# A change to a kernel

A Trainium2 kernel in raw Bass. Each change is traced through the code before it is run; then its result is given, and at the end why.

## The inputs

From the reference program:

~~~python
D_MODEL = 1024
BATCH = 1
SEQ = 128
DEPTH = 2
DEC_BATCH = 1
DEC_SEQ = 512
PAST_LEN = 128
GRID_W = 64
N_BRANCH = 4
BRANCH_W = 256
CONV_W = 3
GQA_HEADS = 4
GQA_KV_HEADS = 2
GQA_GROUP = GQA_HEADS // GQA_KV_HEADS
GQA_HEAD_DIM = 64
RET_HEADS = 4
RET_KEY_DIM = 64
RET_VAL_DIM = 64
RET_CHUNK = 128
DIFF_HEADS = 4
DIFF_HEAD_DIM = 32
Q_BLOCK = 128
ROPE_THETA = 10000.0
EPS = 1e-6
GQA_Q_W = GQA_HEADS * GQA_HEAD_DIM
GQA_KV_W = GQA_KV_HEADS * GQA_HEAD_DIM
RET_QK_W = RET_HEADS * RET_KEY_DIM
RET_V_W = RET_HEADS * RET_VAL_DIM
DIFF_QK_W = DIFF_HEADS * 2 * DIFF_HEAD_DIM
DIFF_V_W = DIFF_HEADS * 2 * DIFF_HEAD_DIM
IN_WIDTHS = (
    BRANCH_W, BRANCH_W, BRANCH_W, BRANCH_W,
    GQA_Q_W, GQA_KV_W, GQA_KV_W, BRANCH_W,
    RET_QK_W, RET_QK_W, RET_V_W, BRANCH_W,
    DIFF_QK_W, DIFF_QK_W, DIFF_V_W, BRANCH_W,
)
IN_W = sum(IN_WIDTHS)
kernel_name = "hybrid_prefix_diffusion_step"
~~~

The reference program's inputs, by name, type and shape:

~~~text
x_prompt: float32 [1, 128, 1024]
x_sample: float32 [1, 512, 1024]
cache_gqa_k: float32 [1, 2, 128, 2, 64]
cache_gqa_v: float32 [1, 2, 128, 2, 64]
cache_diff_k: float32 [1, 2, 128, 4, 2, 32]
cache_diff_v: float32 [1, 2, 128, 4, 64]
state_ret: float32 [1, 2, 2, 4, 64, 64]
c: float32 [1, 1024]
c_ctx: float32 [1024]
w_ada: float32 [2, 1024, 3072]
b_ada: float32 [2, 3072]
norm_gain: float32 [2, 1024]
w_in: float32 [2, 1024, 3840]
conv_w: float32 [2, 3, 256]
gqa_q_gain: float32 [2, 64]
gqa_k_gain: float32 [2, 64]
ret_decay: float32 [2, 2, 4]
diff_lambda: float32 [2, 4, 32]
diff_norm_gain: float32 [2, 64]
w_branch: float32 [2, 4, 256, 1024]
w_mgate: float32 [2, 1024, 4096]
w_out: float32 [2, 1024, 1024]
final_gain: float32 [1024]
~~~

## The kernel

This version passes the check below. Parts that the changes do not touch are left out, as marked.

~~~python
import math
from contextlib import ExitStack
import concourse.bass as bass
import concourse.mybir as mybir
from concourse.alu_op_type import AluOpType as ALU
ACT = mybir.ActivationFunctionType
AX = mybir.AxisListType
F32 = mybir.dt.float32
F32R = mybir.dt.float32r
P = 128
DM = 1024
KT = DM // P
DEPTH = 2
NT = 5
TOK = NT * P
HALF = TOK // 2
GRID_W = 64
RAW = 2
EARLY = 6
EARLY_SLOTS = [2, 3, 4, 5, 1]
CW = 256
WK = KT + 2
EPS = 1e-6
KEYS = 5 * P
CTX_KEYS = 5
O_SCALE = 2.0 ** -30
LAMBDA_INIT = [0.8 - 0.6 * math.exp(-0.3 * l) for l in range(DEPTH)]
A_BG, A_CG, A_IN, A_GATE = 0, 256, 512, 768
B_Q, B_KV, B_GATE = 1024, 1280, 1536
C_Q, C_K, C_V, C_GATE = 1792, 2048, 2304, 2560
D_Q, D_K, D_V, D_GATE = 2816, 3072, 3328, 3584
R_GAIN, R_BADA, R_CONV, R_CTX, R_C, R_END = 0, 16, 64, 76, 84, 92
C_ID, C_ONE, C_RF, C_GF, C_RB, C_GB, C_POS, C_HALF, C_END = 0, 128, 256, 384, 512, 640, 768, 772, 780
ROPE_B, ROPE_D = 4 * 2 * 64, 4 * 2 * 32
class Step:
    def __init__(self, kind, l=0, br="", t=0, h=0, n=0, kt=0, what="", part=0, comps=(), src="", col=0, branch=None,
                 c=0, blk=0, half=0, j=0, pi=0, dest="", b=0, k=0, q=0, of=None):
        self.of = of
        self.kind, self.l, self.br, self.t, self.h, self.n, self.kt = kind, l, br, t, h, n, kt
        self.what, self.part, self.comps, self.src, self.col, self.branch = what, part, comps, src, col, branch
        self.c, self.blk, self.half, self.j, self.pi, self.dest, self.b, self.k, self.q = c, blk, half, j, pi, dest, b, k, q
def spread(main, side):
    out, at = [], 0
    for i, m in enumerate(main):
        out += m
        upto = (i + 1) * len(side) // len(main)
        for s in side[at:upto]:
            out += s
        at = upto
    return out
def staged(rows):
    n = max(g for g, _, _ in rows) + 1
    out = [[] for _ in range(n)]
    for g, _, steps in sorted(rows, key=lambda r: (r[0], r[1])):
        out[g] += steps
    return out
def key_groups(l, br):
    rows = []
    for i, kt in enumerate([0, CTX_KEYS, 1, 2, 3, 4]):
        rows.append((i, 5, [Step("cat", l=l, br=br, what="k", kt=kt)]))
        rows.append((i + 1, 0, [Step("turn", l=l, br=br, what="k", kt=kt)]))
    return staged(rows)
# ... lines 63 to 114 left out
def make_plan():
    plan = []
    n_chunk = [0]
    def chunk(l, src, col, branch=None):
        c = Step("load", l=l, n=n_chunk[0], src=src, col=col, branch=branch)
        n_chunk[0] += 1
        return c
    def pieces(c):
        return [Step("split", l=c.l, n=c.n, part=i, of=c) for i in range(4 if c.branch is None else 5)]
    order = [0, 4, 1, 5, 2, 6, 3, 7]
    early = [Step("asplit", l=0, c=c, q=1) for c in order]
    later = [(l, g, kh) for l, g in ((0, 4), (0, 5), (1, 0), (1, 1), (1, 2), (1, 3), (1, 4), (1, 5)) for kh in range(2)]
    for l in range(DEPTH):
        phases = []
        def ysplits(br):
            return [Step("ysplit", l=l, br=br, half=h) for h in range(2)]
        def tok(src, col, dest):
            c = chunk(l, src, col)
            return c, [[Step("ztok", l=l, n=c.n, t=t, dest=dest)] for t in range(NT)]
# ... lines 134 to 148 left out
        def feat(col, dest):
            c = chunk(l, "w_in", col)
            return c, [[Step("zfeat", l=l, n=c.n, blk=b, half=h, dest=dest)] for b in range(2) for h in range(2)]
        def gates(i, pi, q):
            c = chunk(l, "w_mgate", i * DM + q * CW, branch=i)
            return c, [[Step("gate", l=l, n=c.n, blk=b, half=h),
                        Step("branch", l=l, n=c.n, blk=b, half=h, j=2 * q + b, pi=pi)]
                       for b in range(2) for h in range(2)]
        p1 = wide("w_in", (D_K, "dk"), (D_Q, "dq"), 0) if l else [tok("w_in", D_K, "dk"), tok("w_in", D_Q, "dq")]
# ... lines 158 to 167 left out
        def units(ch):
            out = []
            for c, us in ch:
                for k, u in enumerate(us):
                    out += [[("chunk", c, 2, 1)] * (k == 0) + [Step("pass", l=l, n=c.n, q=0, of=u[0])], [Step("pass", l=l, n=c.n, q=1, of=u[0])], u]
            return out
        def pair(two):
            (ck, _), (cq, _) = two
            k, q = units(two[:1]), units(two[1:])
            k[0][0], q[0] = ("chunk", ck, 1, 1), q[0][1:]
            q[9] = [("chunk", cq, 1, 1)] + q[9]
            kt, qt = ([sum(x[3 * t:3 * t + 3], []) for t in range(NT)] for x in (k, q))
            out = [kt[0]]
            for t in range(NT - 1):
                out += [kt[t + 1], qt[t]]
            return out + [qt[NT - 1]]
        body = []
        flat = lambda groups: [s for g in groups for s in g]
        if l == 0:
            def quarter(j):
                return [Step("adat", l=0, c=order[2 * j + 1]), Step("scales", l=0, part=j), Step("hquarter", l=0, part=j)]
            for i, c in enumerate(order):
                body += [p1[0][0]] * (i == 6) + [early[i]]
                body += [Step("hstat", l=0, t=i - 1)] * (i in (1, 2)) + [Step("xscale", l=0, t=i - 2)] * (i in (2, 3))
                body += [Step("hturn", l=0, t=0)] * (i == 3)
                if i % 2:
                    body += [Step("adat", l=0, c=order[i - 1])]
                elif i:
                    body += quarter(i // 2 - 1)
                if i == 7:
                    first = pieces(p1[0][0])
                    for piece in first:
                        piece.k = 1
                    body += first + [Step("lowpart", of=first[p]) for p in (0, 1)]
                body += [Step("hearly", l=0, t=1)] * (i == 4)
                body += [Step("ada", l=0, c=c, of=early[i])]
            body += [Step("xfirst", l=0, t=t) for t in (2, 3, 4)] + [*quarter(3), Step("lowpart", of=first[2]), Step("lowpart", of=first[3]), Step("hturn", l=0, t=1), Step("hstat", l=0, t=2), Step("xscale", l=0, t=2)]
        if l == 0:
            for i, unit in enumerate(pair(p1)):
                body += unit
                if i in (1, 3, 5):
                    t = 2 + i // 2
                    body += [Step("hturn", l=l, t=t)] + [Step("hstat", l=l, t=t + 1), Step("xscale", l=l, t=t + 1)] * (t + 1 < NT)
        else:
            for i in range(NT + 1):
                body += flat(p1[3 * i:3 * i + 3])
                if i < 3:
                    body += [Step("xscale", l=l, t=4)] * (i == 1) + [Step("hturn", l=l, t=2 + i)]
        body += [Step("decays")] * (l == 0)
        u = units(pa)
# ... lines 218 to 237 left out
        for i, t, part in ((0, NT - 2, 1), (1, NT - 1, 0), (5, NT - 1, 1)):
# ... lines 239 to 303 left out
def number(plan):
# ... lines 305 to 307 left out
    raw_total = [0] * EARLY
    chunk_used, first_piece = {}, {}
    pieces_of, es_turn, head_to, qslot_sc, last_big = {}, {}, {}, {}, {}
    raws, comb_of, v_tiles, z_tiles = {}, {}, {}, {}
    for s in plan:
        k = s.kind
        s.before = dict(n)
        if k in ("load", "asplit"):
            s.slot = EARLY_SLOTS[n["asplit"] % 5] if s.q == 1 else n["raw"] % RAW
            s.last = raws.get(s.slot)
            raws[s.slot] = s
            raw_total[s.slot] += 32 if k == "load" and s.branch is not None else 16
            s.raw_target = raw_total[s.slot]
            n["raw"] += s.q != 1
            if k == "asplit":
                s.a = n["asplit"]
                n["asplit"] += 1
        if k == "split":
            s.rows = (2 * s.part, 2 * s.part + 2)
            s.used = chunk_used.get(s.n - 2)
            n["pieces"] += 1
# ... lines 329 to 380 left out
        if k == "branch":
            s.tg = n["tg"] - 1
            if s.pi == 0:
                n["mod"] = n["tg"]
        if k in ("turn", "pt", "hturn", "rturn") and not (k == "turn" and s.br == "B" and s.what == "q"):
            s.tp = n["tp"]
            s.tp_h = n["hturn"]
            n["tp"] += 1
        if k == "hturn":
            n["hturn"] += 1
        if k in ("pv", "oturn", "yturn", "delta", "rout", "adat") or (k == "turn" and s.br == "B" and s.what == "q"):
            s.to = n["to"]
            n["to"] += 1
        if k in ("map", "rscore"):
            s.sc = n["sc"]
            s.sc_exp, s.sc_sm = n["exps"], n["rscore"]
            n["sc"] += 1
            if k == "map":
                s.map = n["maps"]
# ... lines 400 to 483 left out
        if s.kind in ("hstat", "ystat"):
# ... lines 485 to 488 left out
def build(nc, t_in, t_out, x_mid, gate_rows):
    plan = make_plan()
    ctx = ExitStack()
    with ctx:
        def sb(name, shape, dt=F32):
            return ctx.enter_context(nc.sbuf_tensor(name, shape, dt))
        def bank(name, cols=512):
            return ctx.enter_context(nc.psum_tensor(name, [P, cols], F32))
        def sem(name):
            return ctx.enter_context(nc.semaphore(name))
# ... lines 499 to 520 left out
        cst = sb("cst", [P, 256])
# ... lines 522 to 546 left out
        ident, ones = cst[:, 0:P], cst[:, P:2 * P]
        E, PT, CAT = 0, 4 * TOK, 6 * TOK
        catb = work[:, CAT:CAT + 1024]
        x_res = [za[:, 0:2, :].rearrange("p a b -> p (a b)"), za[:, 2:4, :].rearrange("p a b -> p (a b)"),
                 zv[:, 0:4, :].rearrange("p a b -> p (a b)"), work[:, E:E + 1024],
                 work[:, E + 1024:E + 2048]]
# ... lines 553 to 555 left out
        x_scaled = lambda l, t: mflat[:, (t % 2) * DM:(t % 2 + 1) * DM] if l else x_res[t]
        def raw_slot(i):
            return w_raw[:, i, 0:KT, :] if i < RAW else early_raw[:, i - RAW, :, :] if i < 5 else mflat[:, 0:KT * CW].rearrange("p (k n) -> p k n", k=KT)
        def ada_half(s):
            return raw_slot(s.slot).rearrange("p (a b) n -> p a (b n)", b=2)
        def raw_rows(s):
            a, b = s.rows
            return raw_slot(s.of.slot)[:, a:b, :] if b <= KT else w_raw[:, s.of.slot, a:b, :]
# ... lines 564 to 578 left out
        G = [bank("G0"), bank("G1")]
        BK = bank("BK")
        S = bank("S", 1024)
        TP = bank("TP", 1024)
        TO = bank("TO")
        raw_in = [sem(f"raw_in{i}") for i in range(EARLY)]
        small_in = sem("small_in")
        tables_in, cols_ready, tanh_done, cond_ready = sem("tables_in"), sem("cols_ready"), sem("tanh_done"), sem("cond_ready")
        ada_used, ada_added = sem("ada_used"), sem("ada_added")
# ... lines 588 to 590 left out
        x_in, xr_in = [sem(f"x_in{t}") for t in range(NT)], sem("xr_in")
        state_in, gain_in = sem("state_in"), sem("gain_in")
        hi_done, lo_done = sem("hi_done"), sem("lo_done")
        big_done, big_evac, out_evac = sem("big_done"), sem("big_evac"), sem("out_evac")
        bk_done, bk_evac, tg_used = sem("bk_done"), sem("bk_evac"), sem("tg_used")
        tp_done, tp_evac, h_half = sem("tp_done"), sem("tp_evac"), sem("h_half")
# ... lines 597 to 601 left out
        hh_done, hl_done = sem("hh_done"), sem("hl_done")
        hq_act, hq_dve, hq_hi = sem("hq_act"), sem("hq_dve"), sem("hq_hi")
        y_ready, yh_done, yl_done = sem("y_ready"), sem("yh_done"), sem("yl_done")
        mh_done, ml_done = sem("mh_done"), sem("ml_done")
        onorm_done = sem("onorm_done")
        kdec_done, qdec_done, scan_done = sem("kdec_done"), sem("qdec_done"), sem("scan_done")
        gate_out, gate_in = sem("gate_out"), sem("gate_in")
        x_added, x_new, stored, cache_out = sem("x_added"), sem("x_new"), [sem(f"stored{t}") for t in range(NT)], sem("cache_out")
        y_stored = sem("y_stored")
        dve_step, act_step = sem("dve_step"), sem("act_step")
        setup_act, setup_dve, setup_pe, mod_done = sem("setup_act"), sem("setup_dve"), sem("setup_pe"), sem("mod_done")
        vec_done = sem("vec_done")
        x_tile = lambda l, t: (x_mid[t * P:(t + 1) * P, :] if l else
                               t_in["x_prompt"][0] if t == 0 else t_in["x_sample"][0, (t - 1) * P:t * P, :])
        y_tile = lambda t: t_out["y_prompt"][0] if t == 0 else t_out["y_sample"][0, (t - 1) * P:t * P, :]
        x_mid_tile = lambda t: x_mid[t * P:(t + 1) * P, :]
        vec_index = {}
        for s in plan:
            if s.kind == "vec" and s.part == 1 and (s.br, s.t) != ("D", 0):
                vec_index[(s.l, s.br, s.t)] = len(vec_index) + 1
        on_index, yt_index = {}, {}
        for s in plan:
            if s.kind == "onorm" and s.part == 1:
                on_index[(s.l, s.br, s.t)] = len(on_index) + 1
            if s.kind == "yturn":
                yt_index[(s.l, s.br, s.t)] = len(yt_index) + 1
        def raw_chunk(s):
            w = t_in["w_ada" if s.kind == "asplit" else s.src][s.l]
            col = s.c * CW if s.kind == "asplit" else s.col
            return w[:, col:col + CW].rearrange("(k p) c -> p k c", p=P)
        block = ctx.enter_context(nc.Block())
        @block.sync
        def _(sp):
            sp.dma_start(table[R_CTX:R_C, :], t_in["c_ctx"].rearrange("(r c) -> r c", c=P)).then_inc(tables_in, 16)
            sp.dma_start(table[R_C:R_END, :], t_in["c"].rearrange("b (r c) -> (b r) c", c=P)).then_inc(tables_in, 16)
            sp.dma_start(cst[:, :], t_in["consts"][:, 0:256]).then_inc(tables_in, 16)
            sp.dma_start(table[R_GAIN:R_BADA, :], t_in["norm_gain"].rearrange("l (r c) -> (l r) c", c=P)).then_inc(tables_in, 16)
            sp.dma_start(table[R_BADA:R_CONV, :], t_in["b_ada"].rearrange("l (r c) -> (l r) c", c=P)).then_inc(tables_in, 16)
            sp.dma_start(table[R_CONV:R_CTX, :], t_in["conv_w"].rearrange("l k (r c) -> (l k r) c", c=P)).then_inc(tables_in, 16)
            sp.dma_start(small[:, :], t_in["consts"][:, C_HALF:C_END]).then_inc(small_in, 16)
            for s in plan:
                if s.kind in ("load", "asplit"):
                    if s.last and s.last.kind == "load":
                        sp.wait_ge(lo_done, s.last.last_piece)
                    elif s.last and s.last.q == 1:
                        sp.wait_ge(ada_used, s.last.a + 1)
                    elif s.last:
                        sp.wait_ge(ada_added, s.last.last_use)
                    if s.kind == "asplit" and s.q == 0:
                        sp.dma_start(ada_half(s), t_in["w_ada"][s.l][4 * P * s.half:4 * P * (s.half + 1), 512 * s.c:512 * s.c + 512]
                                     .rearrange("(k p) c -> p k c", p=P)).then_inc(raw_in[s.slot], 16)
                        continue
                    sp.dma_start(raw_slot(s.slot), raw_chunk(s)).then_inc(raw_in[s.slot], 16)
                    if s.kind == "load" and s.branch is not None:
                        q = (s.col % DM)
                        sp.dma_start(w_raw[:, s.slot, KT:WK, :],
                                     t_in["w_branch"][s.l, s.branch][:, q:q + CW].rearrange("(k p) c -> p k c", p=P)
                                     ).then_inc(raw_in[s.slot], 16)
                    if s.kind == "load" and s.n == 1:
                        sp.dma_start(shape_c, t_in["consts"][:, C_RF:C_HALF]).then_inc(consts_in, 16)
                        sp.dma_start(lg[:, :, :, :].rearrange("p l a h -> p (l a h)"),
                                      t_in["ret_decay"].rearrange("l a h -> (l a h)").partition_broadcast(P)).then_inc(params_in, 16)
                        sp.dma_start(rb[:, 0:256], t_in["diff_lambda"].rearrange("l a d -> (l a d)").partition_broadcast(P)).then_inc(params_in, 16)
                        sp.dma_start(qk_gain[:, :, 0, :], t_in["gqa_q_gain"].partition_broadcast(P)).then_inc(params_in, 16)
                        sp.dma_start(qk_gain[:, :, 1, :], t_in["gqa_k_gain"].partition_broadcast(P)).then_inc(params_in, 16)
                        sp.dma_start(d_gain[:, :, :], t_in["diff_norm_gain"].partition_broadcast(P)).then_inc(params_in, 16)
                        sp.dma_start(rope_b[:, :, :, :], t_in["rope_b"].rearrange("p (t a n) -> p t a n", t=4, a=2)).then_inc(consts_in, 16)
                        sp.dma_start(rope_d[:, :, :, :], t_in["rope_d"].rearrange("p (t a n) -> p t a n", t=4, a=2)).then_inc(consts_in, 16)
                if s.kind == "ynorm":
                    sp.wait_ge(x_new, 2 * s.t + s.part + 1)
                    half = slice(512 * s.part, 512 * s.part + 512)
                    sp.dma_start(y_tile(s.t)[:, half], x_res[s.t][:, half]).then_inc(y_stored, 16)
            sp.wait_ge(y_stored, 32 * NT)
        @block.gpsimd
        def _(pool):
            for t in range(2):
                pool.dma_start(x_res[t], x_tile(0, t)).then_inc(x_in[t], 16)
            pool.wait_ge(small_in, 16)
            for s in plan:
                if s.kind == "xfirst":
                    pool.wait_ge(ada_used, s.before["ada"])
                    pool.dma_start(x_res[s.t], x_tile(0, s.t)).then_inc(x_in[s.t], 16)
                if s.kind == "hstat":
                    if s.t == (0 if s.l else 2):
                        if s.l > 0:
                            pool.wait_ge(to_done, s.before["to"])
                        pool.dma_start(kc[:, :], t_in["cache_diff_k"][0, s.l].rearrange("t h c d -> t (h c d)")).then_inc(cache_in, 16)
                        pool.dma_start(zv[:, NT, :], t_in["cache_diff_v"][0, s.l].rearrange("t h d -> t (h d)")).then_inc(cache_in, 16)
                if s.kind == "ztok" and s.t == 0:
                    if s.dest in ("dk", "dv"):
                        pool.wait_ge(big_evac, s.before["big_act"] + 1)
# ... lines 693 to 703 left out
                    if s.dest == "ck":
                        pool.wait_ge(tp_done, s.before["tp"])
                        pool.wait_ge(to_done, s.before["to"])
                        for d, (c, p0) in enumerate([(0, 0), (3, 64)]):
# ... lines 708 to 725 left out
                if s.kind == "gate_out":
                    pool.wait_ge(to_evac, s.before["to"])
                    pool.wait_ge(as_evac, s.before["adas"])
                    pool.wait_ge(tp_evac, s.before["tp"])
                    pool.wait_ge(cache_out, 16 * 6 * (s.l + 1))
                    for c in range(2):
                        pool.dma_start(gate_rows[s.l, c].rearrange("(k p) -> p k", p=P), mod[:, s.l, 2 * KT:3 * KT, c],
                                       allow_slow_non_contiguous=True).then_inc(gate_out, 16)
                if s.kind == "xload":
                    pool.wait_ge(big_done, s.before["big"])
                    if s.l > 0:
                        pool.wait_ge(stored[s.t], 16 * s.l)
                    pool.dma_start(x_res[s.t], x_tile(s.l, s.t)).then_inc(xr_in, 16)
                if s.kind == "gate_in":
                    pool.wait_ge(big_done, s.before["big"])
                    pool.wait_ge(gate_out, 32 * (s.l + 1))
                    pool.dma_start(gate_bc[:, s.c, :], gate_rows[s.l, s.c].partition_broadcast(P)).then_inc(gate_in, 16)
# ... lines 743 to 749 left out
                if s.kind == "xout":
                    pool.wait_ge(x_added, s.before["out"])
                    pool.dma_start(x_mid_tile(s.t), x_res[s.t]).then_inc(stored[s.t], 16)
            for t in range(NT):
                pool.wait_ge(stored[t], 16 * (DEPTH - 1))
# ... lines 755 to 770 left out
        def cat_source(s):
            if s.what == "k":
                return kc[:, :] if s.kt == 0 else za[:, 0 if s.kt == CTX_KEYS else s.kt, 256:512]
            return za[:, s.t, 128 * s.part:128 * s.part + 128] if s.br == "D" else za[:, s.t, 0:256]
        def cat_tile(s):
            return s.t if s.what == "q" else 0 if s.kt == CTX_KEYS else s.kt
        def e_slot(i):
            return work[:, E + i * TOK:E + (i + 1) * TOK]
        def p_slot(m):
            at = (PT, PT + TOK, E + 2 * TOK, E + 3 * TOK)[m.p_slot] + m.p_at
            return work[:, at:at + (P if m.t == 0 else TOK)]
        def y_source(br):
            return merged[:, 2:4, :] if br == "A" else gy[:, :, :]
        A_SLOT = {"bg": 0, "cg": 2, "in": 4, "agate": 6}
        @block.scalar
        def _(act):
            steps = [0]
            def after(ins):
                steps[0] += 1
                ins.then_inc(act_step, 1)
                act.wait_ge(act_step, steps[0])
            act.wait_ge(cols_ready, 1)
            nc.scalar.activation(tanh_c, cols[:, R_CTX:R_END], ACT.Tanh, scale=0.5).then_inc(tanh_done, 1)
            for s in plan:
# ... lines 795 to 805 left out
                            nc.scalar.activation(dq[:, s.l, :, d], lg[:, s.l, d, :], ACT.Exp, scale=pos[:, d:d + 1])
                            nc.scalar.activation(dk[:, s.l, :, d], lg[:, s.l, d, :], ACT.Exp, scale=pos[:, 2 + d:3 + d])
                            nc.scalar.activation(cd[64 * d:64 * d + 64, s.l, :], lg[64 * d:64 * d + 64, s.l, d, :], ACT.Exp, scale=float(P))
                    if i >= 2:
                        act.wait_ge(mask_done, i - 1)
                    for d in range(2):
                        nc.scalar.activation(decay[:, P * (2 * (i % 2) + d):P * (2 * (i % 2) + d + 1)],
                                             rel[:, 2 * d, :], ACT.Exp, scale=lg[:, s.l, d, s.h:s.h + 1]).then_inc(mask_exp, 1)
                if k == "split":
                    act.wait_ge(raw_in[s.of.slot], s.of.raw_target)
                    if s.n >= 2:
                        for done, count in zip((big_done, bk_done), s.used):
                            if count:
                                act.wait_ge(done, count)
                    a, b = s.rows
                    nc.scalar.activation(w_hi[:, s.n % 2, a:b, :], raw_rows(s), ACT.Copy).then_inc(hi_done, 1)
                elif k == "hstat":
                    if s.l == 0:
                        act.wait_ge(x_in[s.t], 16)
                        if s.t:
                            act.wait_ge(sq_done, s.t)
                        nc.scalar.activation(squares, x_res[s.t], ACT.Square, accum_out=ssum[:, s.t:s.t + 1]).then_inc(sq_done, 1)
                elif k == "square":
                    act.wait_ge(x_added, s.of.before["out"] + 1)
                    act.wait_ge(yl_done, s.before["ysplit"])
                    act.wait_ge(sq_done, NT + s.before["square"])
# ... lines 832 to 834 left out
                elif k == "hquarter":
# ... lines 836 to 838 left out
                    nc.scalar.activation(hf[0][:, 2 * j * P:(2 * j + 1) * P], TP[:, j * P:(j + 1) * P], ACT.Identity,
                                         scale=gs[:, 2 * j, 0:1], bias=mod[:, 0, 2 * j, 0:1]).then_inc(tp_evac if j == 3 else hq_act, 1)
                    if j == 3:
                        act.wait_ge(tp_evac, 1)
                        act.wait_ge(h_half, 1)
                    else:
# ... lines 845 to 848 left out
                elif k == "hturn" and (s.l, s.t) != (0, 0):
                    act.wait_ge(mod_done, s.l + 4)
                    act.wait_ge(tp_done, s.tp + 1)
                    done = s.l * NT + s.t
                    if done >= 2:
                        act.wait_ge(hl_done, done - 1)
                    if s.l > 0:
                        act.wait_ge(ml_done, NT * s.l)
                    c = 0 if s.t == 0 else 1
                    turned = S if (s.l, s.t) == (0, 1) else TP
                    for kt in range(4):
                        ins = nc.scalar.activation(hf[s.t % 2][:, kt * P:(kt + 1) * P], turned[:, kt * P:(kt + 1) * P], ACT.Identity,
                                                   scale=gs[:, kt, c:c + 1], bias=mod[:, s.l, kt, c:c + 1])
                    ins.then_inc(tp_evac, 1)
                    act.wait_ge(tp_evac, s.tp + 1)
                    act.wait_ge(h_half, done + 1)
                    if s.big0:
                        act.wait_ge(big_done, s.big0)
                    nc.scalar.activation(h_hi[:, :, s.t * P:(s.t + 1) * P], hf[s.t % 2].rearrange("p (k n) -> p k n", k=KT),
                                         ACT.Copy).then_inc(hh_done, 1)
                elif k in ("ztok", "zfeat", "gate"):
                    g = G[s.bank]
                    if k == "ztok" and s.first:
                        if s.dest in ("bkv", "ck"):
                            act.wait_ge(to_done, s.before["to"])
                            act.wait_ge(cat_lo, s.before["cat"])
                            act.wait_ge(cache_out, 16 * (6 * s.l + (2 if s.dest == "bkv" else 4)))
                    if k == "ztok" and s.dest in ("dk", "dq", "dv"):
                        if s.l > 0:
                            act.wait_ge(stored[2 if s.dest == "dv" else min(s.t // 2, 1)], 16 * s.l)
# ... lines 879 to 882 left out
                    if k == "gate" or s.dest in ("gate", "agate"):
                        if s.tg >= 2:
                            act.wait_ge(tg_used, s.tg - 1)
                    act.wait_ge(big_done, s.big + 1)
                    if k == "ztok":
                        t = s.t
# ... lines 889 to 926 left out
                elif k == "turn":
                    act.wait_ge(tp_done, s.tp + 1)
                    if s.what == "k":
                        act.wait_ge(sc_done, s.before["sc"])
                        m = 8 if s.br == "D" else 4
                        nc.scalar.activation(k_stack[:, 0:m, s.kt * P:(s.kt + 1) * P], TP[:, 0:m * P].rearrange("p (m n) -> p m n", m=m),
                                             ACT.Copy).then_inc(tp_evac, 1)
                    else:
                        act.wait_ge(sc_done, s.q_free)
                        nc.scalar.activation(q_stack[:, s.qs % 2, :, :], TP[:, 0:512].rearrange("p (m n) -> p m n", m=4),
                                             ACT.Copy).then_inc(tp_evac, 1)
                elif k == "map":
                    if s.l > 0 and (s.br, s.t, s.h) == ("D", 0, 0):
# ... lines 940 to 954 left out
                elif k == "pt":
                    n = P if s.t == 0 else TOK
                    act.wait_ge(tp_done, s.tp + 1)
                    if s.pt_free:
                        act.wait_ge(to_done, s.pt_free)
                    nc.scalar.activation(p_slot(s), TP[:, 0:n], ACT.Copy).then_inc(tp_evac, 1)
                elif k == "rturn":
                    act.wait_ge(to_done, s.before["to"])
                    act.wait_ge(tp_done, s.tp + 1)
                    nc.scalar.activation(rt, TP[:, :].rearrange("p (k n) -> p k n", k=8), ACT.Copy).then_inc(tp_evac, 1)
                elif k == "ysplit":
                    if s.br == "A":
# ... lines 967 to 972 left out
                elif k == "msplit":
                    act.wait_ge(tg_used, s.before["tg"])
                    act.wait_ge(big_done, s.before["big"])
                    t = slice(s.t * P, (s.t + 1) * P)
                    nc.scalar.activation(h_hi[:, :, t], merged[:, :, t], ACT.Copy).then_inc(mh_done, 1)
        @block.vector
        def _(dve):
            steps = [0]
            def after(*ins):
                for i in ins:
                    i.then_inc(dve_step, 1)
                steps[0] += len(ins)
                dve.wait_ge(dve_step, steps[0])
            V = nc.vector
            def ask_rstd(s, src, m, width, scratch, eps=EPS):
                after(V.tensor_tensor(scratch, src, src, ALU.mult))
                dve.wait_ge(pow_done, s.pow - 1)
                after(V.tensor_reduce(msq[:, 0:m], scratch, AX.X, ALU.add))
                V.tensor_scalar(st[:, 0:m], msq[:, 0:m], 1.0 / width, eps, ALU.mult, ALU.add).then_inc(pow_ask, 1)
# ... lines 992 to 998 left out
            after(V.scalar_tensor_tensor(out=both, in0=tanh_c.rearrange("p (c k) -> p c k", c=2), scalar=1.0,
                                         in1=cols[:, R_CTX:R_END].rearrange("p (c k) -> p c k", c=2), op0=ALU.add, op1=ALU.mult))
            V.tensor_scalar(cond, cond, 0.5, None, ALU.mult).then_inc(cond_ready, 1)
            lgf = lg[:, :, :, :].rearrange("p l a h -> p (l a h)")
            lam = rb[:, 0:256].rearrange("p (l a b d) -> p l a b d", l=DEPTH, a=2, b=2)
            for s in plan:
# ... lines 1005 to 1028 left out
                if k == "lowpart":
                    s = s.of
                    a, b = s.rows
                    dve.wait_ge(hi_done, s.piece)
                    V.tensor_tensor(w_lo[:, s.n % 2, a:b, :], raw_rows(s), w_hi[:, s.n % 2, a:b, :].bitcast(F32), ALU.subtract).then_inc(lo_done, 1)
                if k == "ada":
                    dve.wait_ge(ada_used, s.a + 1)
                    dve.wait_ge(to_done, s.before["to"])
                    V.tensor_copy(ada_rows[:, :], BK[:, 0:CW]).then_inc(bk_evac, 1)
                elif k == "adat":
                    dve.wait_ge(to_done, s.to + 1)
# ... lines 1040 to 1043 left out
                elif k == "adav":
                    dve.wait_ge(raw_in[s.of.slot], s.of.raw_target)
                    if s.half == 0 and s.part == 0:
                        dve.wait_ge(as_done, s.before["adas"])
# ... lines 1048 to 1051 left out
                    for c in range(2):
                        w = cond[:, 4 * s.half + s.part, c:c + 1]
                        if s.half == 0 and s.part == 0:
                            V.tensor_scalar(ada_sum[:, c, :], row, w, None, ALU.mult).then_inc(ada_added, 1)
                        else:
                            V.scalar_tensor_tensor(out=ada_sum[:, c, :], in0=row, scalar=w, in1=ada_sum[:, c, :],
# ... lines 1058 to 1081 left out
                elif k == "xscale":
# ... lines 1083 to 1085 left out
                    if s.l > 0:
                        dve.wait_ge(ml_done, NT * s.l)
                        dve.wait_ge(mh_done, NT * s.l)
                    V.tensor_scalar(x_scaled(s.l, s.t), x_res[s.t], rs[:, s.t:s.t + 1], None, ALU.mult).then_inc(xs_done, 1)
                elif k == "hquarter":
                    j = s.part
# ... lines 1092 to 1104 left out
                elif k == "hturn" and (s.l, s.t) != (0, 0):
                    dve.wait_ge(tp_done, s.tp + 1)
                    dve.wait_ge(mod_done, s.l + 4)
                    done = s.l * NT + s.t
                    if done >= 2:
                        dve.wait_ge(hh_done, done - 1)
                        dve.wait_ge(hl_done, done - 1)
                    c = 0 if s.t == 0 else 1
                    turned = S if (s.l, s.t) == (0, 1) else TP
                    for kt in range(4, KT):
                        ins = V.tensor_scalar(hf[s.t % 2][:, kt * P:(kt + 1) * P], turned[:, kt * P:(kt + 1) * P], gs[:, kt, c:c + 1],
                                              mod[:, s.l, kt, c:c + 1], ALU.mult, ALU.add)
                    ins.then_inc(h_half, 1)
                    dve.wait_ge(hh_done, done + 1)
                    V.tensor_tensor(h_lo[:, :, s.t * P:(s.t + 1) * P], hf[s.t % 2].rearrange("p (k n) -> p k n", k=KT),
                                    h_hi[:, :, s.t * P:(s.t + 1) * P].bitcast(F32), ALU.subtract).then_inc(hl_done, 1)
                elif k == "zfeat" and s.dest in ("gate", "agate"):
                    half = slice(s.half * HALF, (s.half + 1) * HALF)
                    dst = gy[:, s.blk, half] if s.dest == "gate" else merged[:, A_SLOT[s.dest] + s.blk, half]
                    dve.wait_ge(big_evac, s.before["big_act"] + 1)
                    V.scalar_tensor_tensor(out=dst, in0=tg[:, s.tg % 2, :], scalar=1.0, in1=dst, op0=ALU.add,
                                           op1=ALU.mult).then_inc(tg_used, 1)
                elif k == "branch":
                    half = slice(s.half * HALF, (s.half + 1) * HALF)
                    dve.wait_ge(bk_done, s.bk + 1)
                    dve.wait_ge(big_evac, s.before["big_act"])
# ... lines 1131 to 1200 left out
                elif k == "map":
                    dve.wait_ge(sc_done, s.sc + 1)
                    col, n = s.es % 8, len(s.comps)
                    if s.t == 0:
                        V.tensor_reduce(neg_max[:, col:col + n], S[:, :].rearrange("p (a n) -> p a n", a=2)[:, 0:n, 0:P], AX.X, ALU.max,
                                        negate=True).then_inc(max_ready, 1)
                    else:
                        V.tensor_reduce(neg_max[:, col:col + 1], S[:, :].rearrange("p (a n) -> p a n", a=2)[:, :, 0:HALF], AX.XY, ALU.max,
                                        negate=True).then_inc(max_ready, 1)
                elif k == "comb":
                    col, n = s.es % 8, P if s.t == 0 else TOK
                    inv = e_inv[:, s.t % 2, s.h, :]
                    dve.wait_ge(exp_done, s.exps)
                    if s.br == "B":
                        after(V.reciprocal(inv[:, 0:1], e_sum[:, col:col + 1]))
                        V.tensor_scalar(e_slot(s.e_at[0])[:, 0:n], e_slot(s.e_at[0])[:, 0:n], inv[:, 0:1], None, ALU.mult).then_inc(comb_done, 1)
                        continue
                    r = ratio[:, s.h:s.h + 1]
# ... lines 1219 to 1270 left out
                elif k == "delta":
                    dve.wait_ge(tp_done, s.before["tp"])
                    dve.wait_ge(to_done, s.to + 1)
                    src = TO[:, 0:256].rearrange("p (h n) -> p h n", h=4)
# ... lines 1275 to 1294 left out
                elif k == "qdecay":
                    dve.wait_ge(tp_done, s.before["tp"])
                    x = za[:, s.t, 0:256].rearrange("p (h d) -> p h d", h=4).unsqueeze(2).broadcast_to([P, 4, 2, 64])
                    V.tensor_tensor(catb[:, 0:512].rearrange("p (h a d) -> p h a d", h=4, a=2), x,
# ... lines 1299 to 1312 left out
                elif k == "out":
                    dve.wait_ge(big_done, s.big + 1)
                    dve.wait_ge(xr_in, 16 * NT * (s.l + 1))
                    dve.wait_ge(gate_in, 32 * (s.l + 1))
# ... lines 1317 to 1322 left out
                    dve.wait_ge(out_evac, s.before["out"] + 1)
                    V.tensor_tensor(x_res[s.t][:, half], x_res[s.t][:, half], tmp, ALU.add).then_inc(x_added, 1)
                elif k == "ystat":
                    dve.wait_ge(pow_done, s.pow - 1)
# ... lines 1327 to 1336 left out
        def _(pe):
            mm = nc.tensor.matmul
            def tp_free(s):
                if s.tp:
                    pe.wait_ge(tp_evac, s.tp)
                if s.tp_h:
                    pe.wait_ge(h_half, s.tp_h)
            pe.wait_ge(tables_in, 16 * 6)
            nc.tensor.transpose(TP[:, 0:R_END], table[0:R_END, :], ident[0:R_END, 0:R_END]).then_inc(setup_pe, 1)
            pe.wait_ge(cond_ready, 1)
            for s in plan:
                k = s.kind
                if k in ("pass", "ztok", "zfeat", "gate", "out"):
# ... lines 1350 to 1359 left out
                    else:
                        pe.wait_ge(hl_done, NT * (s.l + 1))
                    pe.wait_ge(hi_done, s.pieces if s.piece0 is None or i else s.piece0 + 1)
                    w = s.n % 2
                    token = s.kind in ("ztok", "out")
# ... lines 1365 to 1373 left out
                    if i == 2:
                        pe.wait_ge(lo_done, s.pieces if s.piece0 is None else s.piece0 + 1)
                    for kt in range(KT):
                        first, last = i == 0 and kt == 0, i == 2 and kt == KT - 1
# ... lines 1378 to 1385 left out
                    if i == 2:
                        ins.then_inc(big_done, 1)
                if k == "branch":
                    if s.bk_evac:
# ... lines 1390 to 1392 left out
                    pe.wait_ge(yl_done, s.before["ysplit"] - 1 + s.half)
                    pe.wait_ge(lo_done, s.pieces)
                    half = slice(s.half * HALF, (s.half + 1) * HALF)
                    c = slice(s.blk * P, (s.blk + 1) * P)
                    w = s.n % 2
                    for i, (a, b) in enumerate([(w_hi, y_hi), (w_hi, y_lo), (w_lo, y_hi)]):
                        for kt in range(2):
                            ins = mm(BK[:, 0:HALF], a[:, w, KT + kt, c], b[:, kt, half], start=i == 0 and kt == 0, stop=i == 2 and kt == 1)
                    ins.then_inc(bk_done, 1)
                if k == "ada":
                    if s.bk_evac:
                        pe.wait_ge(bk_evac, s.bk_evac)
                    if s.bk_tg:
                        pe.wait_ge(tg_used, s.bk_tg)
                    pe.wait_ge(raw_in[s.of.slot], s.of.raw_target)
                    raw = raw_slot(s.of.slot)
                    for kt in range(KT):
                        r = 32 * (kt % 4)
                        ins = mm(BK[r:r + 32, 0:CW], cond_w[:, 2 * kt:2 * kt + 32], raw[:, kt, :], start=kt < 4, stop=kt >= 4, tile_position=(0, r))
                    ins.then_inc(ada_used, 1)
                elif k == "adat":
                    if s.to:
# ... lines 1415 to 1454 left out
                elif k == "map":
# ... lines 1456 to 1459 left out
                    if s.before["adas"]:
                        pe.wait_ge(as_evac, s.before["adas"])
                    pe.wait_ge(to_evac if s.br == "B" else tp_evac, s.q_need)
                    if s.br == "B" and s.t == 0 and s.h == 0:
                        pe.wait_ge(tp_evac, s.k_need)
                    for i, comp in enumerate(s.comps):
                        if s.t == 0:
# ... lines 1467 to 1482 left out
                elif k == "pv":
                    if s.to:
                        pe.wait_ge(to_evac, s.to)
                    pe.wait_ge(tp_evac, s.tp_need)
                    pe.wait_ge(big_evac, s.v_need)
                    if s.t > 0:
# ... lines 1489 to 1523 left out
                elif k == "rscore":
# ... lines 1525 to 1528 left out
                    if s.before["adas"]:
                        pe.wait_ge(as_evac, s.before["adas"])
                    pe.wait_ge(tp_evac, s.before["tp"])
                    for h in range(4):
                        r = slice(64 * (h % 2), 64 * (h % 2) + 64)
# ... lines 1534 to 1550 left out
INS = ["x_prompt", "x_sample", "cache_gqa_k", "cache_gqa_v", "cache_diff_k", "cache_diff_v", "state_ret", "c", "c_ctx",
       "w_ada", "b_ada", "norm_gain", "w_in", "conv_w", "gqa_q_gain", "gqa_k_gain", "ret_decay", "diff_lambda",
       "diff_norm_gain", "w_branch", "w_mgate", "w_out", "final_gain"]
OUTS = [("y_prompt", (1, P, DM)), ("y_sample", (1, 4 * P, DM)), ("gqa_k", (1, DEPTH, P, 2, 64)), ("gqa_v", (1, DEPTH, P, 2, 64)),
# ... lines 1555 to 1575 left out
def kernel(**inputs):
# ... lines 1577 to 1582 left out
    t_in = {n: nc.dram_tensor("in_" + n, a.shape, F32, kind="ExternalInput").ap() for n, a in arrays.items()}
    t_out = {n: nc.dram_tensor("out_" + n, shape, F32, kind="ExternalOutput").ap() for n, shape in OUTS}
    x_mid = nc.dram_tensor("x_mid", (NT * P, DM), F32, kind="Internal").ap()
    gate_rows = nc.dram_tensor("gate_rows", (DEPTH, 2, DM), F32, kind="Internal").ap()
# ... lines 1587 to 1590 left out
~~~

## The check

Each version is built for the chip and then run in the instruction-level simulator with its race detector on. The run must end, and the outputs must be finite and agree with the reference within bounds. A version can fail by a data race, a semaphore race, a deadlock, NaN or inf, wrong values, a read of memory that it has not written, or a refusal by the build. The simulator fills memory that was never written with NaN and refuses most reads of bytes that still belong to an earlier tile.

## Change 1, to the kernel above

~~~diff
--- before.py
+++ after.py
@@ -19,6 +19,7 @@
 EARLY = 6
 EARLY_SLOTS = [2, 3, 4, 5, 1]
 CW = 256
+WARM_ADA, WARM_TURN = 1, 2
 WK = KT + 2
 EPS = 1e-6
 KEYS = 5 * P
@@ -185,26 +186,27 @@
         flat = lambda groups: [s for g in groups for s in g]
         if l == 0:
             def quarter(j):
-                return [Step("adat", l=0, c=order[2 * j + 1]), Step("scales", l=0, part=j), Step("hquarter", l=0, part=j)]
+                return [Step("adat", l=0, c=order[2 * j + 1]), Step("warm", part=WARM_TURN), Step("scales", l=0, part=j), Step("hquarter", l=0, part=j)]
             for i, c in enumerate(order):
-                body += [p1[0][0]] * (i == 6) + [early[i]]
+                body += [early[i]]
                 body += [Step("hstat", l=0, t=i - 1)] * (i in (1, 2)) + [Step("xscale", l=0, t=i - 2)] * (i in (2, 3))
                 body += [Step("hturn", l=0, t=0)] * (i == 3)
                 if i % 2:
                     body += [Step("adat", l=0, c=order[i - 1])]
                 elif i:
                     body += quarter(i // 2 - 1)
-                if i == 7:
-                    first = pieces(p1[0][0])
-                    for piece in first:
-                        piece.k = 1
-                    body += first + [Step("lowpart", of=first[p]) for p in (0, 1)]
                 body += [Step("hearly", l=0, t=1)] * (i == 4)
-                body += [Step("ada", l=0, c=c, of=early[i])]
-            body += [Step("xfirst", l=0, t=t) for t in (2, 3, 4)] + [*quarter(3), Step("lowpart", of=first[2]), Step("lowpart", of=first[3]), Step("hturn", l=0, t=1), Step("hstat", l=0, t=2), Step("xscale", l=0, t=2)]
+                body += [Step("ada", l=0, c=c, of=early[i])] + [Step("warm", part=WARM_ADA)] * (i > 1)
+            first = pieces(p1[0][0])
+            for piece in first:
+                piece.k = 1
+            body += [p1[0][0]] + [Step("xfirst", l=0, t=2)] + first[:2] + quarter(3) + first[2:]
+            second = Step("hturn", l=0, t=1, part=1)
+            body += [Step("lowpart", of=piece) for piece in first[:2]] + [second] + [Step("lowpart", of=piece) for piece in first[2:]]
+            body += [Step("hround", l=0, t=1, of=second), Step("hstat", l=0, t=2), Step("xscale", l=0, t=2)]
         if l == 0:
             for i, unit in enumerate(pair(p1)):
-                body += unit
+                body += unit + [Step("xfirst", l=0, t=t) for t in (3, 4)] * (i == 0)
                 if i in (1, 3, 5):
                     t = 2 + i // 2
                     body += [Step("hturn", l=l, t=t)] + [Step("hstat", l=l, t=t + 1), Step("xscale", l=l, t=t + 1)] * (t + 1 < NT)
@@ -316,7 +318,7 @@
             s.slot = EARLY_SLOTS[n["asplit"] % 5] if s.q == 1 else n["raw"] % RAW
             s.last = raws.get(s.slot)
             raws[s.slot] = s
-            raw_total[s.slot] += 32 if k == "load" and s.branch is not None else 16
+            raw_total[s.slot] += 0 if k == "load" and s.n == 0 else 32 if k == "load" and s.branch is not None else 16
             s.raw_target = raw_total[s.slot]
             n["raw"] += s.q != 1
             if k == "asplit":
@@ -387,6 +389,7 @@
             s.tp_h = n["hturn"]
             n["tp"] += 1
         if k == "hturn":
+            s.of = s
             n["hturn"] += 1
         if k in ("pv", "oturn", "yturn", "delta", "rout", "adat") or (k == "turn" and s.br == "B" and s.what == "q"):
             s.to = n["to"]
@@ -608,6 +611,7 @@
         gate_out, gate_in = sem("gate_out"), sem("gate_in")
         x_added, x_new, stored, cache_out = sem("x_added"), sem("x_new"), [sem(f"stored{t}") for t in range(NT)], sem("cache_out")
         y_stored = sem("y_stored")
+        first_in = [sem(f"first_in{i}") for i in range(4)]
         dve_step, act_step = sem("dve_step"), sem("act_step")
         setup_act, setup_dve, setup_pe, mod_done = sem("setup_act"), sem("setup_dve"), sem("setup_pe"), sem("mod_done")
         vec_done = sem("vec_done")
@@ -651,13 +655,19 @@
                         sp.dma_start(ada_half(s), t_in["w_ada"][s.l][4 * P * s.half:4 * P * (s.half + 1), 512 * s.c:512 * s.c + 512]
                                      .rearrange("(k p) c -> p k c", p=P)).then_inc(raw_in[s.slot], 16)
                         continue
+                    if s.kind == "load" and s.n == 0:
+                        for i in range(4):
+                            sp.dma_start(raw_slot(s.slot)[:, 2 * i:2 * i + 2, :], raw_chunk(s)[:, 2 * i:2 * i + 2, :]).then_inc(first_in[i], 16)
+                        continue
                     sp.dma_start(raw_slot(s.slot), raw_chunk(s)).then_inc(raw_in[s.slot], 16)
                     if s.kind == "load" and s.branch is not None:
                         q = (s.col % DM)
                         sp.dma_start(w_raw[:, s.slot, KT:WK, :],
                                      t_in["w_branch"][s.l, s.branch][:, q:q + CW].rearrange("(k p) c -> p k c", p=P)
                                      ).then_inc(raw_in[s.slot], 16)
-                    if s.kind == "load" and s.n == 1:
+                if s.kind == "xfirst":
+                    sp.dma_start(x_res[s.t], x_tile(0, s.t)).then_inc(x_in[s.t], 16)
+                    if s.t == NT - 1:
                         sp.dma_start(shape_c, t_in["consts"][:, C_RF:C_HALF]).then_inc(consts_in, 16)
                         sp.dma_start(lg[:, :, :, :].rearrange("p l a h -> p (l a h)"),
                                       t_in["ret_decay"].rearrange("l a h -> (l a h)").partition_broadcast(P)).then_inc(params_in, 16)
@@ -678,9 +688,6 @@
                 pool.dma_start(x_res[t], x_tile(0, t)).then_inc(x_in[t], 16)
             pool.wait_ge(small_in, 16)
             for s in plan:
-                if s.kind == "xfirst":
-                    pool.wait_ge(ada_used, s.before["ada"])
-                    pool.dma_start(x_res[s.t], x_tile(0, s.t)).then_inc(x_in[s.t], 16)
                 if s.kind == "hstat":
                     if s.t == (0 if s.l else 2):
                         if s.l > 0:
@@ -812,7 +819,10 @@
                         nc.scalar.activation(decay[:, P * (2 * (i % 2) + d):P * (2 * (i % 2) + d + 1)],
                                              rel[:, 2 * d, :], ACT.Exp, scale=lg[:, s.l, d, s.h:s.h + 1]).then_inc(mask_exp, 1)
                 if k == "split":
-                    act.wait_ge(raw_in[s.of.slot], s.of.raw_target)
+                    if s.n:
+                        act.wait_ge(raw_in[s.of.slot], s.of.raw_target)
+                    else:
+                        act.wait_ge(first_in[s.part], 16)
                     if s.n >= 2:
                         for done, count in zip((big_done, bk_done), s.used):
                             if count:
@@ -860,13 +870,15 @@
                         ins = nc.scalar.activation(hf[s.t % 2][:, kt * P:(kt + 1) * P], turned[:, kt * P:(kt + 1) * P], ACT.Identity,
                                                    scale=gs[:, kt, c:c + 1], bias=mod[:, s.l, kt, c:c + 1])
                     ins.then_inc(tp_evac, 1)
-                    act.wait_ge(tp_evac, s.tp + 1)
+                if k == "hround" or k == "hturn" and (s.l, s.t) != (0, 0) and s.part == 0:
+                    done = s.l * NT + s.t
+                    act.wait_ge(tp_evac, s.of.tp + 1)
                     act.wait_ge(h_half, done + 1)
-                    if s.big0:
-                        act.wait_ge(big_done, s.big0)
+                    if s.of.big0:
+                        act.wait_ge(big_done, s.of.big0)
                     nc.scalar.activation(h_hi[:, :, s.t * P:(s.t + 1) * P], hf[s.t % 2].rearrange("p (k n) -> p k n", k=KT),
                                          ACT.Copy).then_inc(hh_done, 1)
-                elif k in ("ztok", "zfeat", "gate"):
+                if k in ("ztok", "zfeat", "gate"):
                     g = G[s.bank]
                     if k == "ztok" and s.first:
                         if s.dest in ("bkv", "ck"):
@@ -1115,10 +1127,12 @@
                         ins = V.tensor_scalar(hf[s.t % 2][:, kt * P:(kt + 1) * P], turned[:, kt * P:(kt + 1) * P], gs[:, kt, c:c + 1],
                                               mod[:, s.l, kt, c:c + 1], ALU.mult, ALU.add)
                     ins.then_inc(h_half, 1)
+                if k == "hround" or k == "hturn" and (s.l, s.t) != (0, 0) and s.part == 0:
+                    done = s.l * NT + s.t
                     dve.wait_ge(hh_done, done + 1)
                     V.tensor_tensor(h_lo[:, :, s.t * P:(s.t + 1) * P], hf[s.t % 2].rearrange("p (k n) -> p k n", k=KT),
                                     h_hi[:, :, s.t * P:(s.t + 1) * P].bitcast(F32), ALU.subtract).then_inc(hl_done, 1)
-                elif k == "zfeat" and s.dest in ("gate", "agate"):
+                if k == "zfeat" and s.dest in ("gate", "agate"):
                     half = slice(s.half * HALF, (s.half + 1) * HALF)
                     dst = gy[:, s.blk, half] if s.dest == "gate" else merged[:, A_SLOT[s.dest] + s.blk, half]
                     dve.wait_ge(big_evac, s.before["big_act"] + 1)
@@ -1399,6 +1413,9 @@
                         for kt in range(2):
                             ins = mm(BK[:, 0:HALF], a[:, w, KT + kt, c], b[:, kt, half], start=i == 0 and kt == 0, stop=i == 2 and kt == 1)
                     ins.then_inc(bk_done, 1)
+                if k == "warm":
+                    for _ in range(s.part):
+                        mm(G[1][:, 0:CW], ident, cst[:, :], start=True, stop=True)
                 if k == "ada":
                     if s.bk_evac:
                         pe.wait_ge(bk_evac, s.bk_evac)
~~~

### Trace

1. The diff, hunk by hunk.
   - Constants `WARM_ADA, WARM_TURN = 1, 2`.
   - Layer 0 plan: `warm` steps; load 0 moves behind all eight `asplit`s; `xfirst` 2 follows load 0, and 3 and 4 follow the first unit; splits 2,3 move behind quarter 3; `hturn` of t=1 becomes part=1 plus `hround`.
   - `number`: load 0 adds 0 to `raw_total`; every `hturn` gets `s.of = s`.
   - Four semaphores `first_in`.
   - SP: load 0 as four DMAs of two k-rows; `xfirst` DMAs into `x_res[2..4]`; constants now follow `xfirst` 4.
   - Pool: `xfirst` and its `ada_used` wait removed.
   - ACT: split of chunk 0 waits `first_in`; `hturn` cut in two, chain restarts at `if k in ("ztok"...)`.
   - DVE: same cut, restart at `if k == "zfeat"`.
   - PE: `warm` writes `G[1][:, 0:CW]`.

2. Load 0 counts. Do the slot 0 targets still agree? `n["raw"] += s.q != 1` still counts load 0, so slot = 0 and load 1 gets slot 1. Slot 0 total stays 0 after load 0, and no DMA of load 0 increments `raw_in[0]`. Load 2, if it has no branch, targets 16 and adds 16. Slot 1: `asplit` a=4 gives 16, load 1 gives 32. `n_chunk` runs over both layers, so `s.n == 0` with kind `load` occurs once. The counts agree.

3. First splits. `act.wait_ge(first_in[s.part], 16)` for parts 0..3; each part reads rows (2·part, 2·part+2), exactly the slice `2 * i:2 * i + 2` that `first_in[i]` covers. The Trainium skill's DMA page says only the full 16 means all data landed, and that in-flight DMAs should not share a semaphore; each of these four has its own. Closed. The DVE low part reads the same raw rows after `hi_done` reaches `s.piece`, so it follows ACT's wait.

4. Reuse of slot 0. Load 2 waits `lo_done` at `s.last.last_piece`. Are the low parts still four in order 0,1,2,3? The plan lists `first[:2]`, then `second`, then `first[2:]`: yes, and splits also run 0,1 then 2,3, so piece numbers are as before.

5. Cross waits around quarter 3. ACT order: split 0, split 1, hquarter 3, split 2, split 3, hturn 1, hround. DVE order: adat, scales, hquarter 3, low 0, low 1, hturn 1 half, low 2, low 3, hround. DVE low 0,1 need ACT splits 0,1, which need only `first_in`. Low 2,3 need splits 2,3, which stand ahead of ACT's hturn. ACT hround waits `h_half >= 2`, given by DVE hturn before low 2. DVE hround waits `hh_done >= 2`, given by ACT hround. No cycle. ACT hquarter 3 waits `h_half >= 1`, produced by the DVE hquarter earlier in its queue, on the printed part; the inner lines are left out.

6. Split `hturn`. Does `hround` have its fields? `of=second`; `second` is a `hturn`, so `tp` is set in `number`, and `big0`, set in a left-out line, was already read on every non-(0,0) `hturn`. For ordinary `hturn`, part = 0 and `s.of = s`, so the second block runs in place as before. For (0,0) both blocks are excluded. `hround` has l=0, t=1: done = 1, hf[1], waits `tp_evac >= 2`, `h_half >= 2`. ACT reads S columns 0..511 and DVE 512..1023, which are different banks, so the PSUM collision the Trainium skill warns of does not arise.

7. Restarted chains. Could a kind run twice? `split`, `hstat`, `square`, `hquarter` match none of the printed later ACT tests (`ztok`, `turn`, `map`, `pt`, `rturn`, `ysplit`, `msplit`). On DVE, `lowpart` rebinds `s` but not `k`. The left-out branches sit in the same former elif chain, where a second test of an earlier kind would have been dead code. It closes on the printed tests.

8. `warm`. Operands: `ident` [128,128] and `cst` [128,256], output 256 fp32 columns: 1 KiB in one bank. Who wrote `cst`? The DMA on `tables_in`, and PE waits `tables_in, 16 * 6`, all six, before the loop. Is G[1] in use? Every `warm` lies before the first `pass` in layer 0; ADA goes to BK, turns to TP, S and TO. The next printed owners of G are the passes on the same PE queue, and the Trainium skill's TensorE page says matmuls start and complete in program order. ACT reads G only after `big_done`, incremented by a later matmul; the pass overwrites with its own start. Counts: 1 for i=2..7 and 2 per quarter. No semaphore is needed for G[1].

9. `xfirst` on SP. The removed line is `pool.wait_ge(ada_used, s.before["ada"])`, which was 8. What does SP hold now? Asplits go to slots 2,3,4,5,1,2,3,4; the sixth to eighth wait `ada_used` 1,2,3. So `xfirst` 2 goes out behind `ada_used >= 3`. Load 1, if the marker in the first unit places it there, waits `ada_used >= 5`. Would `x_res[2]` (zv 0..3) or `x_res[3]`, `x_res[4]` (work 0..2047) overlap an ADA raw slot? Slot 1 is `w_raw` and slot 5 `mflat`; slots 2..4 are `early_raw`, whose allocation is left out. It needs 3·8·256 = 6144 columns. The printed layout of work uses up to CAT+1024 = 4864, and zv has six tiles of 256 = 1536. `k_stack`, with 8 rows and six key tiles of 128, is 6144, an exact fit. The printed lines show no overlap, but cannot exclude one.

10. Pool after the removal. At hstat 2 in layer 0 the cache DMAs into `kc` and `zv[:, NT, :]` no longer follow the removed `ada_used` wait. `x_res[2]` ends at zv tile 3, so the two do not overlap; `kc` is read by `cat_source` only later. Again only an unseen alias with `early_raw` would hurt.

11. Readers of the moved data. ACT hstat waits `x_in[s.t]` 16, one increment per tile, so the change of issuer keeps the count. xscale writes follow that. Constants: still two `consts_in` plus shape, and five `params_in`, all sent once at t = 4; SP reaches it after load 1 without waiting for chunk 0's low parts, provided the unit's marker loads no further chunk; the expansion is left out. The waits for them belong to later steps.

12. Weighing. Nothing printed yields a fault that must occur. The riskiest new access is the SP write to `x_res[2..4]` without the old count of 8 on `ada_used`; on the printed layout these bytes are zv and work, not `w_raw` or `mflat`, and the sizes speak against `early_raw` lying there. For the other accesses the closing lines are the `first_in` waits and PE order on G[1]. The forecast is a pass, with a data race as the chief alternative.

Verdict before the run: it passes the check (chance of passing: 73 in 100).

### Result

The version passed the check. It also gave the right result on a Trainium2 chip.

## Why change 1 passed

A near version failed with a semaphore race:

~~~text
SemaphoreRace: Activation (I-544) waits for semaphore $100 raw_in0 >= 16, which can be met by SP (I-72) (incremented it to 16) and also by SP (I-75) (incremented it to 64): on hardware the wait may pass after either.
~~~

From that version to this one:

~~~diff
--- before.py
+++ after.py
@@ -319,5 +319,5 @@
             s.last = raws.get(s.slot)
             raws[s.slot] = s
-            raw_total[s.slot] += 64 if k == "load" and s.n == 0 else 32 if k == "load" and s.branch is not None else 16
+            raw_total[s.slot] += 0 if k == "load" and s.n == 0 else 32 if k == "load" and s.branch is not None else 16
             s.raw_target = raw_total[s.slot]
             n["raw"] += s.q != 1
@@ -612,4 +612,5 @@
         x_added, x_new, stored, cache_out = sem("x_added"), sem("x_new"), [sem(f"stored{t}") for t in range(NT)], sem("cache_out")
         y_stored = sem("y_stored")
+        first_in = [sem(f"first_in{i}") for i in range(4)]
         dve_step, act_step = sem("dve_step"), sem("act_step")
         setup_act, setup_dve, setup_pe, mod_done = sem("setup_act"), sem("setup_dve"), sem("setup_pe"), sem("mod_done")
@@ -657,5 +658,5 @@
                     if s.kind == "load" and s.n == 0:
                         for i in range(4):
-                            sp.dma_start(raw_slot(s.slot)[:, 2 * i:2 * i + 2, :], raw_chunk(s)[:, 2 * i:2 * i + 2, :]).then_inc(raw_in[s.slot], 16)
+                            sp.dma_start(raw_slot(s.slot)[:, 2 * i:2 * i + 2, :], raw_chunk(s)[:, 2 * i:2 * i + 2, :]).then_inc(first_in[i], 16)
                         continue
                     sp.dma_start(raw_slot(s.slot), raw_chunk(s)).then_inc(raw_in[s.slot], 16)
@@ -819,5 +820,8 @@
                                              rel[:, 2 * d, :], ACT.Exp, scale=lg[:, s.l, d, s.h:s.h + 1]).then_inc(mask_exp, 1)
                 if k == "split":
-                    act.wait_ge(raw_in[s.of.slot], s.of.raw_target if s.n else 16 * (s.part + 1))
+                    if s.n:
+                        act.wait_ge(raw_in[s.of.slot], s.of.raw_target)
+                    else:
+                        act.wait_ge(first_in[s.part], 16)
                     if s.n >= 2:
                         for done, count in zip((big_done, bk_done), s.used):
~~~

Load 0 now arrives as four DMAs, and `split` reads it piece by piece, so no wait may be met by the DMA of another piece in place of its own. Part i is fetched into rows `2 * i:2 * i + 2` with `.then_inc(first_in[i], 16)`, and the reader waits `act.wait_ge(first_in[s.part], 16)` before reading `(2 * s.part, 2 * s.part + 2)`.

The near version put all four on `raw_in[s.slot]` and waited `16 * (s.part + 1)`. For part 0 that is 16, which any of the four could supply. The message says so: `raw_in0 >= 16` can be met by I-72 (to 16) or by I-75 (to 64, which is 4 × 16); these are likely the first and last piece. The rule comes from the message, and the Trainium skill's DMA page agrees: engines finish independently, so DMAs that are in flight together and awaited one by one need a semaphore each.

`raw_total[s.slot] += 0` goes with it: `raw_in[0]` gets nothing from load 0, so later targets on slot 0 start from 0. A leftover 64 there would leave later slot-0 targets above what arrives (not run).

The `warm` matmuls are harmless: they write `G[1]` before the first `pass` on the same queue, and `cst` is covered by `tables_in, 16 * 6`.

The trace in hindsight. The forecast was right. Step 3 decided it: the slice of each `first_in[i]` equals the rows of its `split`, one semaphore per DMA. Step 2 closed the companion count. The near run confirms the hazard that step 3 named.

Step 9 left one doubt, whether `x_res[2..4]` share bytes with `early_raw`; its size argument was a guess over a left-out allocation. The pass shows no race there. Steps 5, 7 and 11 also leaned in part on left-out lines (inner `hquarter`, other branches, the chunk marker), and step 6 on a left-out `big0`; the pass shows no harm in the simulator, and the chip gave the right result.

To carry over. When one load is cut into several DMAs that are in flight together and whose pieces are awaited separately, check that each piece has its own semaphore and that the running target of the old shared semaphore drops by what no longer reaches it.
